# A change to a kernel

A Trainium2 kernel in raw Bass. Each change is traced through the code before it is run; then its result is given, and at the end why.

## The inputs

From the reference program:

~~~python
D_MODEL = 2048
BATCH = 1
SEQ = 256
DEPTH = 1
PLE_DIM = 256
MIX_WIDTH = D_MODEL
HG_KEY = 128
HG_VAL = 128
HG_WIDTH = MIX_WIDTH // 2
HG_HEADS = HG_WIDTH // HG_KEY
ATT_HEAD_DIM = 128
ATT_WIDTH = MIX_WIDTH - HG_WIDTH
ATT_HEADS = ATT_WIDTH // ATT_HEAD_DIM
DILATED_BRANCHES = ((128, 1), (512, 4), (2048, 16))
ATT_BLOCK = 128
CHUNK = 64
D_FF = 5632
CONV_WIDTH = 3
EPS = 1e-6
IN_SIZES = (HG_WIDTH, HG_WIDTH, HG_WIDTH, HG_WIDTH, ATT_WIDTH, ATT_WIDTH, ATT_WIDTH)
IN_COLS = sum(IN_SIZES)
MEM_LEN = 256
HEAD_DIM = 128
N_CONV_GROUPS = 4
CONV_W = N_CONV_GROUPS * HEAD_DIM
CONV_K = 31
N_FOX_HEADS = 8
FOX_W = N_FOX_HEADS * HEAD_DIM
N_MEM_HEADS = 4
MEM_W = N_MEM_HEADS * HEAD_DIM
MIX_W = CONV_W + FOX_W + MEM_W
Q_BLOCK = 128
FORGET_BIAS_INIT = 2.0
D_IN = 3 * CONV_W + 4 * FOX_W + N_FOX_HEADS + 2 * MEM_W
_drawn_inputs = setup_inputs
def setup_inputs(seed=0):
    out = dict(first_inputs(seed))
    for name, value in second_inputs(seed + 1).items():
        if name != "x":
            out[name + "_2"] = value
    return out
def setup_inputs(seed=0):
    import zlib
    import numpy as np
    out = dict(_drawn_inputs(seed))
    spreads = {}
    factors = {'conv_b': 3.489,
     'mem_2': 3.391,
     'norm_g_2': 4.972,
     'mem_norm_g_2': 8.0,
     'b_f_2': 64.0,
     'conv_b_2': 39.043,
     'conv_ln_g_2': 42.152,
     'conv_ln_b_2': 171.871,
     'w_mem_kv_2': 3.228}
    for name, (base, spread) in spreads.items():
        noise = np.random.default_rng([zlib.crc32(name.encode()), seed]).standard_normal(out[name].shape)
        drawn = base * np.exp(spread * noise) if base else spread * noise
        out[name] = __import__('jax').numpy.asarray(drawn.astype(out[name].dtype))
    for name, factor in factors.items():
        out[name] = (out[name] * factor).astype(out[name].dtype)
    return out
~~~

## The kernel

This version passes the check below. Parts that the changes do not touch are left out, as marked.

~~~python
from contextlib import ExitStack
import numpy as np
import concourse.bass as bass
from concourse import mybir
F32 = mybir.dt.float32
F32R = mybir.dt.float32r
BF16 = mybir.dt.bfloat16
U8 = mybir.dt.uint8
ALU = mybir.AluOpType
ACT = mybir.ActivationFunctionType
AX_X = mybir.AxisListType.X
P = 128
T = 256
# ... lines 14 to 51 left out
TILES_OUT = KT - 4
TOKEN_CELLS = (KT - TILES_OUT) * P
OUT_PARTS = 3
# ... lines 55 to 79 left out
def build(nc, a, out):
    with ExitStack() as ctx:
# ... lines 82 to 89 left out
        def over(name, region_at, offset, shape, dt=F32):
            return nc.alloc_sbuf_tensor_at(name, shape, dt, offset=region_at + offset)
# ... lines 92 to 113 left out
        cols = sb("cols", [P, 32])
        dummy = sb("dummy", [P, 8])
        x_col = dummy[:, 4:6]
# ... lines 117 to 119 left out
        mult = sb("mult", [P, 3 * P], BF16)
# ... lines 121 to 127 left out
        big_at = at[0]
        big = sb("big", [P, FT, 2 * T], F32R)
        KB = 1024
# ... lines 131 to 176 left out
        mixed = over("mixed", big_at, 64 * KB, [P, KT, T])
        sq1 = over("sq1", big_at, 80 * KB, [P, T])
        mem_again = over("mem_again", big_at, 48 * KB, [P, KT, T])
        first_up = over("first_up", big_at, 82 * KB, [P, 2, T])
        y = over("y", a_at, 0, [P, KT, T])
        p_raw = over("p_raw", a_at, 20 * KB, [P, 2, T])
        sq2 = over("sq2", a_at, 22 * KB, [P, T])
        y_sq = over("y_sq", a_at, 23 * KB, [P, T])
        xs_p = act_a[:, 8:10, :]
        xs_h = big[:, 0:KT, :]
        pe_out = over("pe_out", big_at, 32 * KB, [P, KT, T])
        pg_x = over("pg_x", big_at, 48 * KB, [P, 2, T])
        pg_s = over("pg_s", big_at, 50 * KB, [P, 2, T])
        ahead = over("ahead", big_at, 56 * KB, [P, BW])
        xs_y = big[:, 0:KT, :]
        xs_cv = big[:, 40:44, :]
        w2 = [32 * KB]
        def work2(name, shape):
            t = over(name, big_at, w2[0], shape)
            w2[0] += (int(np.prod(shape[1:])) * 4 + 31) // 32 * 32
            assert w2[0] <= 80 * KB
# ... lines 198 to 206 left out
        wfg_rows = over("wfg_rows", big_at, w2[0], [P, KT, P // 4])
# ... lines 208 to 223 left out
        fox_bias = work2("fox_bias", [P, 3 * P])
        c_wide = over("c_wide", big_at, 24 * KB, [P, HEADS, T])
        sq4 = work2("sq4", [P, 2, T])
        sq3 = sq4[:, 0, :]
        y_parts = (slice(0, 4), slice(4, 8), slice(8, 10), slice(10, 12), slice(12, 14), slice(14, 16))
        h4 = over("h4", a_at, 0, [P, TILES_OUT, T])
        token_sum = over("token_sum", a_at, 12 * KB, [P, TOKEN_CELLS])
        token_sq = over("token_sq", a_at, 14 * KB, [P, TOKEN_CELLS])
# ... lines 232 to 238 stand in the diff
        ps_sc = ctx.enter_context(nc.psum_tensor("ps_sc", [P, 2 * T], F32))
        ps_t = ctx.enter_context(nc.psum_tensor("ps_t", [P, 2 * T], F32))
        bank_a = ctx.enter_context(nc.psum_tensor("bank_a", [P, 2 * T], F32))
        ps_a, ps_cross = bank_a[:, 0:T], bank_a[:, T:T + P]
        bank_b = ctx.enter_context(nc.psum_tensor("bank_b", [P, 2 * T], F32))
        ps_b = bank_b[:, 0:T]
        wide_banks = [ps_lev[:, b, :, :].rearrange("p a b -> p (a b)") for b in range(2)]
        first_outputs = [ps_lev[:, 0, 0, :], ps_lev[:, 1, 0, :], ps_b]
        gate_banks = [wide_banks[1], ps_sc[:, :], ps_t[:, :], wide_banks[1]]
        out_banks = [ps[:, 0, :], ps[:, 1, :], wide_banks[0], ps[:, 1, :]]
        whole_outputs = [ps_lev[:, 0, 0, :], ps_lev[:, 1, 0, :], ps_sc[:, 0:T], ps_t[:, 0:T]]
        tail_banks = [ps[:, 0, :], ps[:, 1, :], ps_t[:, :]]
        pair_banks = [*wide_banks, ps_sc[:, :], ps_t[:, :], bank_b[:, :], ps[:, 0, :], ps[:, 1, :]]
        S = {}
        def s(name):
            if name not in S:
                S[name] = sem(name)
# ... lines 256 to 267 stand in the diff
            return s(kind), n
        steps = {name: (kind, n * count) for kind, count, names in (
            ("square_added", KT, ("mixed_acc", "y_acc", "h3_acc", "h4_acc")),
            ("gain_put", KT, ("mixed_gain", "y_gain", "h4_gain")),
            ("residual_made", QUARTERS, ("h1_made", "h2_made")),
            ("tile_high", KT, ("xs_mem_hi", "xs_u_hi")),
            ("quarter_squared", QUARTERS, ("x_squared", "h1_sq")),
        ) for n, name in enumerate(names)}
# ... lines 276 to 288 left out
        def x_part(c):
            return slice(KT + c * KT * T // QUARTERS if c else 0, KT + (c + 1) * KT * T // QUARTERS)
        def x_pair(n):
            return slice(KT + 2 * n * T if n else 0, KT + 2 * (n + 1) * T)
# ... lines 293 to 300 left out
        def split_of(k):
            return next(n for n, (k0, k1) in enumerate(SPLITS) if k0 <= k < k1)
        def landings(i, per, start, j):
            return i * (16 * per // NS) + 16 * ((start + j) // NS + 1)
        def by_tile(t, first, tile, m, inner=1):
            return bass.AP(t.tensor, t.offset + first, [t.ap[0], (tile, 2), (2 * m, P // (2 * m)), (inner, m)])
# ... lines 307 to 310 left out
        def tail_part(c):
            return slice(c * TILES_OUT * P // OUT_PARTS, (c + 1) * TILES_OUT * P // OUT_PARTS)
        def quarter(c):
            return slice(c * KT // QUARTERS, (c + 1) * KT // QUARTERS)
# ... lines 315 to 323 left out
        def _(sp):
            def load(g, source, slot):
                if not (isinstance(g, int) and g <= FIRST):
                    sp.wait_ge(w_used, g - (NS - 1))
                width = source.shape[-1]
                sp.dma_start(stage[:, slot, 0:width], source).then_inc(w_landed[slot], 16)
            def load_run(start, count, source):
                n = count // NS
                with sp.Fori(0, n) as i:
# ... lines 333 to 336 left out
            def constant(dst, name, done="consts_in"):
                full = tuple(slice(None) for _ in dst.shape)
                sp.dma_start(dst[full], a[name]).then_inc(s(done), 16)
            for n, (k0, k1) in enumerate(CHUNKS):
                sp.dma_start(three[:, k0:k1, :, :], a["w_three"][:, k0:k1, :, :]).then_inc(chunk_landed(n), 16)
            load(3, a["w_a"][3 - FIRST], 3)
            load(4, a["w_a"][4 - FIRST], 0)
            sp.dma_start(vec[:, :], a["vec"]).then_inc(s("consts_in"), 16)
# ... lines 345 to 353 left out
            sp.wait_ge(s("mix_done"), HEADS)
            for c in range(2 * QUARTERS):
                load(G_OUT + NS + c, a["w_a"][G_OUT + NS + c - FIRST], (G_OUT + NS + c) % NS)
                if c >= QUARTERS:
                    part = x_part(c - QUARTERS)
                    sp.dma_start(x_in[:, part], a["xT"][:, part]).then_inc(s("later_in"), 16)
            load_run(G_OUT + 3 * NS, G_UP - G_OUT - 3 * NS, a["w_a"][G_OUT + 3 * NS - FIRST:G_UP - FIRST])
            load_run(G_UP, NS, a["w_a"][G_UP - FIRST:G_UP + NS - FIRST])
            sp.dma_start(mem_again[:, :, :], a["memT"]).then_inc(s("later_in"), 16)
            load_run(G_UP + NS, G_DOWN - G_UP - NS, a["w_a"][G_UP + NS - FIRST:G_DOWN - FIRST])
            load_run(G_DOWN, 4, a["w_down"][0:4])
            sp.wait_ge(w_used, G_DOWN)
            sp.dma_start(p_raw[:, :, :], a["pT"]).then_inc(s("side_in"), 16)
# ... lines 367 to 369 left out
            sp.wait_ge(w_hi, G_PG + 1)
            sp.dma_start(ahead[:, :], a["w_b"][G_AHEAD - G_PE]).then_inc(w_landed[G_AHEAD % NS], 16)
            load_run(G_AHEAD + 1, G_CONV + 3 - G_AHEAD, a["w_b"][G_AHEAD + 1 - G_PE:])
            sp.wait_ge(s("h3_ready"), KT)
            sp.dma_start(bias_fox, a["bias_fox"]).then_inc(s("fox_in"), 16)
            sp.dma_start(wfg[:, :, :], a["wfg"]).then_inc(s("fox_in"), 16)
            load_run(G_CONV + 4, G_FOX + 1 - G_CONV, a["w_b"][G_CONV + 4 - G_PE:])
            sp.wait_ge(*event("c_ready"))
            sp.dma_start(a["c_rows"], cc[:, :]).then_inc(s("fox_in"), 16)
            load(G_FOX + 5, a["w_b"][G_FOX + 5 - G_PE], (G_FOX + 5) % NS)
            sp.wait_ge(s("fox_in"), 3 * 16)
            sp.dma_start(c_wide[:, :, :], a["c_rows"].rearrange("(o h) t -> o h t", o=1).to_broadcast([P, HEADS, T])).then_inc(s("fox_in"), 16)
            load_run(G_FOX + 6, G_OUT2 + NS - G_FOX - 6, a["w_b"][G_FOX + 6 - G_PE:G_OUT2 + NS - G_PE])
            sp.dma_start(token_gain[:, :], a["g_tail"].to_broadcast([P, TOKEN_CELLS])).then_inc(s("side_in"), 16)
            load_run(G_OUT2 + NS, N_BLOCKS - G_OUT2 - NS, a["w_b"][G_OUT2 + NS - G_PE:])
            features = slice(0, TILES_OUT * P)
            sp.wait_ge(*event("out_0"))
# ... lines 387 to 399 stand in the diff
        def _(act):
            chain = Chain(act, scalar_step)
            link = chain.link
            def ahead_hi():
                act.wait_ge(w_landed[G_AHEAD % NS], landings(0, NS, G_AHEAD, 0))
                act.wait_ge(w_used, G_AHEAD - NS + 1)
                act.activation(whi[:, G_AHEAD % NS, :], ahead[:, :], ACT.Copy).then_inc(w_hi, 1)
            def hi(start, i, per, j, cells=KT):
                slot = (start + j) % NS
                act.wait_ge(w_landed[slot], landings(i, per, start, j))
                act.activation(whi[:, slot, 0:cells * P], stage[:, slot, 0:cells * P], ACT.Copy).then_inc(w_hi, 1)
            def hi_in_halves(g):
                slot = g % NS
                act.wait_ge(w_landed[slot], landings(0, NS, g, 0))
                act.activation(whi[:, slot, 0:BW // 2], stage[:, slot, 0:BW // 2], ACT.Copy).then_inc(s("part_hi"), 1)
                act.activation(whi[:, slot, BW // 2:], stage[:, slot, BW // 2:], ACT.Copy).then_inc(w_hi, 1)
            def evac(u, b, ahead=0, bank=None, blocks=1):
                act.wait_ge(w_used, u + ahead + 1)
                act.wait_ge(out_free, u + 1)
                act.activation(small[:, b, :], (ps[:, b, :] if bank is None else bank)[:, T:2 * T], ACT.Copy).then_inc(small_ready, blocks)
            def inverse_root(t, waits, done, tables=True):
# ... lines 421 to 424 left out
                act.activation(t, t, ACT.Exp, scale=-0.5).then_inc(done, 1)
            def root_tables():
                act.preload_act_table_set("natural_log_exp_and_others")
            def norm(t, name, sums):
                act.wait_ge(*event(name + "_summed"))
                link(act.activation(t, sums, ACT.Ln, scale=1.0 / D, bias=eps[:, 0:1]))
                act.activation(t, t, ACT.Exp, scale=-0.5).then_inc(event(name + "_norm")[0], 1)
            def split_hi(dst, src, done, scale=1.0):
                act.activation(dst, src, ACT.Copy, scale=scale).then_inc(step(done, 0)[0] if done in steps else s(done), 1)
# ... lines 434 to 437 left out
            act.activation(dummy[:, 1:2], dummy[:, 0:1], ACT.Copy).then_inc(small_ready, FIRST)
# ... lines 439 to 442 left out
            def x_tile_hi(c):
                await_x(act, c)
                act.activation(act_a[:, c, 0:T], h[:, c, :], ACT.Copy, scale=x_gain[:, c:c + 1]).then_inc(s("xs_x_hi"), 1)
            act.wait_ge(s("xg"), WHOLE)
            act.activation(act_a[:, quarter(0), 0:T], xg[:, :, :], ACT.Copy).then_inc(s("xs_x_hi"), 1)
            squared(0)
            for k0, k1 in SPLITS:
# ... lines 450 to 453 left out
                act.activation(three_hi[:, k0:k1, :, :], three[:, k0:k1, :, :], ACT.Copy).then_inc(s("part_hi"), 1)
# ... lines 455 to 457 left out
            act.activation(whi[:, 3, BW // 2:], stage[:, 3, BW // 2:], ACT.Copy).then_inc(s("part_hi"), 1)
            act.activation(whi[:, 3, 0:BW // 2], stage[:, 3, 0:BW // 2], ACT.Copy).then_inc(w_hi, FIRST + 1)
# ... lines 460 to 466 left out
            def attention_turned(n):
                wait(act, "p_turned", n + 1)
                act.activation(pT[:, :], ps_t[:, 0:3 * P], ACT.Copy).then_inc(s("pT_ready"), 1)
            def attention_out(n):
                wait(act, "att_out", n + 1)
                for half, order in ((slice(0, P), slice(0, P)), (slice(P, T), slice(T - 1, P - 1, -1))):
                    act.activation(xs_mix[:, bass.ds(HEADS + n, 1), half], ps_b[:, order].unsqueeze(1), ACT.Copy).then_inc(s("att_hi"), 1)
            def recurrence_out(n):
                wait(act, "o_done", 2 * n + 2)
                act.activation(xs_mix[:, bass.ds(n, 1), 0:T], osb[:, :].unsqueeze(1), ACT.Copy).then_inc(s("o_hi"), 1)
            def tanh(e, x, lin, done, i, scale=1.0):
                wait(act, lin, i + 1)
                act.activation(e[:, :], x[:, :], ACT.Tanh, scale=scale).then_inc(s(done), 1)
            def turned(dst, ready):
                act.wait_ge(s(ready), 1)
                act.activation(dst, ps_t[:, 0:T].rearrange("p (a b) -> p a b", a=2), ACT.Copy).then_inc(s("values_kept"), 1)
            def values_kept(i, u):
# ... lines 484 to 486 left out
                for t in range(2):
                    act.activation(values[:, t, :, :], ps_t[:, t * T:(t + 1) * T].rearrange("p (a b) -> p a b", a=2), ACT.Copy,
                                   scale=x_col[:, t:t + 1]).then_inc(s("values_kept"), 1)
            def attention_exp(i):
                wait(act, "att_max", i + 1)
                act.activation(sm[:, 0:P], sm[:, 0:P], ACT.Exp, bias=cols[:, 2:3]).then_inc(s("att_exp"), 1)
                act.activation(sm[:, P:3 * P], sm[:, P:3 * P], ACT.Exp, bias=cols[:, 3:4]).then_inc(s("att_exp"), 1)
            def cross(i):
                wait(act, "lev_ready", i * 5 + 5)
                act.activation(sT[:, P:2 * P], ps_cross, ACT.Copy).then_inc(s("cross_ready"), 1)
# ... lines 497 to 500 left out
            def first_head():
# ... lines 502 to 512 left out
                act.activation(x_col[:, :], ps_t[:, T:2 * T:P], ACT.Copy).then_inc(event("x_col")[0], 1)
# ... lines 514 to 518 left out
            def second_head():
# ... lines 520 to 525 left out
                act.activation(ones_r[:, :], ones[:, :], ACT.Copy).then_inc(event("ones_rounded")[0], 1)
# ... lines 527 to 542 left out
                act.wait_ge(*event("x_col"))
# ... lines 544 to 601 left out
            for j in range(4):
                act.wait_ge(w_used, U_OUT + j + 1)
                act.wait_ge(out_free, U_OUT + j + 1)
                act.activation(small[:, j % 2, :], out_banks[j][:, T:2 * T], ACT.Copy).then_inc(small_ready, 1)
# ... lines 606 to 631 left out
            def split_gated(pair):
                act.wait_ge(s("gv_done"), pair + 1)
                act.activation(big[:, bass.ds(pair, 1), 0:T], cy[:, 1:2, :], ACT.Copy).then_inc(s("xs_g_hi"), 1)
            def mlp_pairs(i, first=False, last=False):
                for q in range(2):
                    u = U_UP + 4 * i + 2 * q
                    pair = 2 * i + q
                    if first and not q:
                        hi(G_UP, 0, 4, 3)
                        for n, bank in enumerate(wide_banks):
                            act.wait_ge(w_used, u + n + 1)
                            act.wait_ge(out_free, u + n + 1)
                            act.activation(small[:, n, :], bank[:, T:2 * T], ACT.Copy).then_inc(small_ready, 1)
# ... lines 645 to 674 left out
            def down_pair(i, first=False, last=False):
                for j in range(8):
# ... lines 677 to 681 left out
                    if j % 4 == 3:
                        act.wait_ge(w_used, G_DOWN + 8 * i + j + 1)
                        act.wait_ge(out_free, U_DOWN + 2 * i + j // 4 + 1)
                        act.activation(small[:, j // 4, :], ps[:, j // 4, T:2 * T], ACT.Copy).then_inc(small_ready, 1)
# ... lines 686 to 697 left out
            def keep(pairs):
                for p in pairs:
                    o = 2 * p + 1
                    output_made(act, G_PE + o // 8, o % 8, 7, o // 8 * 7)
                    act.activation(pe_out[:, 2 * p:2 * p + 2, :], pair_banks[p % len(pair_banks)].rearrange("p (a b) -> p a b", a=2),
                                   ACT.Copy).then_inc(s("pe_kept"), 1)
            def split_h2(n):
                act.wait_ge(*step("h2_made", n + 1))
                act.activation(xs_h[:, y_parts[n], 0:T], h[:, y_parts[n], :], ACT.Copy).then_inc(s("xs_h_hi"), 1)
# ... lines 707 to 718 left out
            def split_h3(k):
                act.wait_ge(s("h3_ready"), k + 1)
                act.activation(act_a[:, bass.ds(k, 1), 0:T], h[:, bass.ds(k, 1), :], ACT.Copy,
                               scale=column("norm_g_2", k)).then_inc(s("xs_n_hi"), 1)
# ... lines 723 to 741 left out
            for n in range(GROUPS):
# ... lines 743 to 750 left out
                if n == GROUPS - 1:
                    root_tables()
                    act.wait_ge(*event("z_abs"))
                    act.activation(z1[:, :], z1[:, :], ACT.Exp, scale=-1.0).then_inc(event("z_exp")[0], 1)
                    act.wait_ge(*event("z_exp"))
                    act.activation(z1[:, :], z1[:, :], ACT.Ln, bias=1.0).then_inc(event("z_ln")[0], 1)
                act.wait_ge(s("cv_lin"), n + 1)
                act.activation(ce[:, :], cx[:, 1, :], ACT.Tanh, scale=0.5).then_inc(s("cv_sig"), 1)
                if n == 0:
                    hi(G_CONV, 0, 0, 4)
            def fox_turned(n):
                wait(act, "fp_turned", n + 1)
                act.activation(fpT[:, 0:3 * P], ps_t[:, 0:3 * P], ACT.Copy).then_inc(s("fpT_ready"), 1)
            def fox_out(n):
                wait(act, "fo_done", n + 1)
                act.activation(xs_y[:, bass.ds(GROUPS + n, 1), 0:T], fo[:, :].unsqueeze(1), ACT.Copy).then_inc(s("fo_hi"), 1)
# ... lines 767 to 773 left out
            def tap_products(i, j):
# ... lines 775 to 777 left out
                for k in range(GROUPS):
                    act.activation(made[:, k:k + 1, :], upad[:, k:k + 1, bass.ds(4 * i + j, T)], ACT.Copy,
                                   scale=tap_column(4 * i + j, k)).then_inc(s("product_made"), 1)
# ... lines 781 to 794 left out
            def fox_values_kept(gr):
                act.wait_ge(w_used, fox_values_block(gr) + FOX_GROUP)
                wait(act, "fo_ready", gr * FOX_GROUP)
                act.wait_ge(*event("rcol_ready"))
                for t in range(2):
                    act.activation(fvfour[:, t, :], wide_banks[t], ACT.Copy, scale=cols[:, 28 + t:29 + t]).then_inc(s("fvtok_ready"), 1)
            def fox_head(i, before=None):
# ... lines 802 to 817 left out
                act.activation(fge[:, :], fgx[:, :], ACT.Tanh, scale=0.5).then_inc(s("fg_tanh"), 1)
                wait(act, "fox_max", i + 1)
                act.activation(fs[:, 0:P], fs[:, 0:P], ACT.Exp, bias=cols[:, 10:11], accum_out=cols[:, 12:13]).then_inc(s("fox_exp"), 1)
                act.activation(fs[:, P:3 * P], fs[:, P:3 * P], ACT.Exp, bias=cols[:, 11:12], accum_out=cols[:, 13:14]).then_inc(s("fox_exp"), 1)
# ... lines 822 to 826 left out
            def memory_turned(n):
                act.wait_ge(s("mp_turned"), n + 1)
                act.activation(fpT[:, :], ps_t[:, :], ACT.Copy).then_inc(s("mpT_ready"), 1)
            def memory_out(n):
                act.wait_ge(s("mo_done"), n + 1)
                act.activation(xs_y[:, GROUPS + HEADS + n, 0:T], fo[:, :], ACT.Copy).then_inc(s("mo_hi"), 1)
            for n in range(MEM_HEADS):
# ... lines 834 to 843 left out
                for t in range(2):
                    act.activation(fs[:, t * T:t * T + T], ps_sc[:, t * T:t * T + T], ACT.Exp, bias=cols[:, 20 + t:21 + t],
                                   accum_out=cols[:, 22 + t:23 + t]).then_inc(s("mem_exp"), 1)
                act.wait_ge(s("mg_lin"), n + 1)
                act.activation(fge[:, :], fgx[:, :], ACT.Tanh, scale=0.5).then_inc(s("mg_tanh"), 1)
                act.wait_ge(s("mv_turned"), n + 1)
                act.activation(fvtok[:, :, :], ps_b.rearrange("p (a b) -> p a b", a=2), ACT.Copy).then_inc(s("mvtok_ready"), 1)
            act.wait_ge(s("cl_ready"), GROUPS)
            act.activation(usq[:, :, :], uc[:, :, :], ACT.Tanh, scale=0.5).then_inc(event("cl_sig")[0], 1)
            for k in range(GROUPS):
# ... lines 854 to 857 left out
                if k == 0:
                    act.wait_ge(*event("cs_ready"))
                    act.activation(xs_cv[:, :, 0:T], uc[:, :, :], ACT.Copy).then_inc(s("xs_cv_hi"), 1)
# ... lines 861 to 863 left out
                act.activation(usq[:, k, :], sg_c[:, k, :], ACT.Tanh, scale=0.5).then_inc(s("cg_sig"), 1)
# ... lines 865 to 874 left out
            act.wait_ge(*event("rest_turned"))
            act.activation(token_rest[:, :], bank_b[:, :], ACT.Copy).then_inc(event("rest_kept")[0], 1)
            def token_root_made(half, src):
                one = slice(half, half + 1)
                squares = act.activation(token_sq[:, :], src, ACT.Square, accum_out=cols[:, 2 + half:3 + half])
                if half:
                    squares.then_inc(event("squared_1")[0], 1)
                    act.wait_ge(*event("squared_1"))
                else:
                    link(squares)
                act.wait_ge(*event("base_ready"))
# ... lines 886 to 901 stand in the diff
            link = chain.link
            def lo(start, i, per, j, cells=KT):
                dve.wait_ge(w_hi, i * per + (start + j + 1))
                slot = (start + j) % NS
                part = slice(0, cells * P)
                dve.tensor_tensor(wlo[:, slot, part], stage[:, slot, part], whi[:, slot, part].bitcast(F32),
                                  ALU.subtract).then_inc(w_lo, 1)
            def ahead_lo():
# ... lines 910 to 986 left out
            middle, half, ex = cols[:, 16:24], cols[:, 24:32], cols[:, 8:16]
# ... lines 988 to 1009 left out
            def attention_split(n):
                wait(dve, "att_hi", 2 * n + 2)
                for half, order, low in ((slice(0, P), slice(0, P), slice(T, T + P)),
                                         (slice(P, T), slice(T - 1, P - 1, -1), slice(T + P, 2 * T))):
                    dve.tensor_tensor(xs_mix[:, bass.ds(HEADS + n, 1), low], ps_b[:, order].unsqueeze(1),
                                      xs_mix[:, bass.ds(HEADS + n, 1), half].bitcast(F32), ALU.subtract).then_inc(s("att_split"), 1)
# ... lines 1016 to 1050 left out
            def attention_max(i):
# ... lines 1052 to 1056 left out
                dve.tensor_scalar(cols[:, 2:4], cols[:, 0:2], -1.0, None, ALU.mult).then_inc(s("att_max"), 1)
            def attention_weights(i):
# ... lines 1059 to 1063 left out
                dve.tensor_scalar(sm[:, 0:P], sm[:, 0:P], cols[:, 6:7], None, ALU.mult).then_inc(s("p_ready"), 1)
                dve.tensor_scalar(sm[:, P:3 * P], sm[:, P:3 * P], cols[:, 7:8], None, ALU.mult).then_inc(s("p_ready"), 1)
# ... lines 1066 to 1356 left out
            def logits_added():
                dve.wait_ge(*event("fl_parts"))
                dve.tensor_copy(fs[:, 0:T], ps_t[:, 0:T]).then_inc(event("fl_added")[0], 1)
            def logits_bent():
# ... lines 1361 to 1364 left out
                dve.tensor_tensor(z1[:, :], zf[:, :], z1[:, :], ALU.max).then_inc(event("z_abs")[0], 1)
                link(dve.tensor_scalar(zf[:, :], zf[:, :], 0.0, None, ALU.min))
            for n in range(GROUPS):
# ... lines 1368 to 1384 left out
                if n == 1:
# ... lines 1386 to 1388 left out
                    dve.tensor_tensor(wfg_rows[:, :, 0:HEADS], wfg[:, :, :],
                                      column("norm_g_2", 0, KT).unsqueeze(2).to_broadcast([P, KT, HEADS]),
                                      ALU.mult).then_inc(event("wfg_ready")[0], 1)
# ... lines 1392 to 1397 left out
            def forget_gate():
                dve.wait_ge(*event("z_ln"))
                link(dve.tensor_tensor(z2[:, :], z1[:, :], zf[:, :], ALU.subtract))
                dve.tensor_tensor_scan(cc[:, :], one8[:, :], z2[:, :], 0.0, ALU.mult, ALU.add).then_inc(event("c_ready")[0], 1)
# ... lines 1402 to 1409 left out
            def fox_values(gr, before=None):
                for j in range(FOX_GROUP):
                    lo(fox_values_block(gr) + j + 3, 0, 0, 0)
                    if gr == 0 and j == 0:
                        dve.wait_ge(*event("rstd_turned"))
                        dve.tensor_copy(cols[:, 28:30], bank_b[:, 0:T:P]).then_inc(event("rcol_ready")[0], 1)
# ... lines 1416 to 1419 left out
            def fox_head(i, before=None):
# ... lines 1421 to 1439 left out
                dve.tensor_scalar(cols[:, 10:12], cols[:, 8:10], -1.0, None, ALU.mult).then_inc(s("fox_max"), 1)
# ... lines 1441 to 1443 left out
                dve.tensor_scalar(fs[:, 0:P], fs[:, 0:P], cols[:, 14:15], None, ALU.mult).then_inc(s("fp_ready"), 1)
                dve.tensor_scalar(fs[:, P:3 * P], fs[:, P:3 * P], cols[:, 15:16], None, ALU.mult).then_inc(s("fp_ready"), 1)
# ... lines 1446 to 1464 left out
            for n in range(MEM_HEADS):
                u = U_MEM + 2 * n
                if n == 3:
                    dve.wait_ge(*event("usq_summed"))
# ... lines 1469 to 1476 left out
                dve.tensor_scalar(cols[:, 20:22], cols[:, 18:20], -1.0, None, ALU.mult).then_inc(s("mem_max"), 1)
# ... lines 1478 to 1486 left out
                if n == 1:
# ... lines 1488 to 1490 left out
                    dve.tensor_tensor(usq[:, :, :], uc[:, :, :], uc[:, :, :], ALU.mult).then_inc(event("usq_ready")[0], 1)
# ... lines 1492 to 1496 left out
            dve.wait_ge(*event("cl_sig"))
            dve.scalar_tensor_tensor(out=uc[:, :, :], in0=usq[:, :, :], scalar=1.0, in1=uc[:, :, :],
                                     op0=ALU.add, op1=ALU.mult).then_inc(event("cs_ready")[0], 1)
# ... lines 1500 to 1524 left out
            def out2(i, j, ahead):
# ... lines 1526 to 1531 left out
                dve.tensor_tensor(h4[:, bass.ds(k, 1), :], tmp[:, j % 2:j % 2 + 1, :], h[:, bass.ds(k, 1), :],
# ... lines 1533 to 1537 left out
            dve.wait_ge(*event("rest_turned"))
            dve.tensor_scalar(cols[:, 0:2], ps_a[:, 0:2], 1.0 / D, EPS, ALU.mult, ALU.add).then_inc(event("base_ready")[0], 1)
            def first_tokens_scaled():
                dve.wait_ge(*event("spread_0"))
                n = TILES_OUT // OUT_PARTS
                by = ps_sc[:, 0:P].unsqueeze(1).to_broadcast([P, n, P])
                for c in range(OUT_PARTS):
                    made = o_out[:, 0, tail_part(c)].rearrange("p (k t) -> p k t", t=P)
# ... lines 1546 to 1564 stand in the diff
            chain = Chain(pool, pool_step)
            link = chain.link
            def decays(i):
                wait(pool, "fk_ready", i + 1)
                wait(pool, "q_ready", i + 1)
                wait(pool, "lev_ready", i * 5)
                for L in range(LEVELS):
                    m = 2 ** L
# ... lines 1573 to 1609 left out
            def token_norm(i, first=False):
                for q in range(4):
# ... lines 1612 to 1614 left out
                    src = first_up[:, q, :] if first and q < 2 else tmp[:, q % 2, :]
                    pool.tensor_tensor(upb[:, q % 2, 2:T + 2], src, rstd[:, :], ALU.mult).then_inc(s("up_ready"), 1)
# ... lines 1617 to 1644 left out
            def add_tap(i, j):
                made = (sg_c, usq)[j % 2]
                for half in range(2):
                    pair = slice(2 * half, 2 * half + 2)
                    pool.wait_ge(s("product_made"), i * 16 + 4 * j + 2 * half + 2)
                    if not (isinstance(i, int) and j == 1):
                        pool.wait_ge(s("product_added"), i * 8 + 2 * (j - 1) + half - 1)
# ... lines 1652 to 1669 left out
            pool.wait_ge(*event("usq_ready"))
# ... lines 1671 to 1673 left out
            squares_and_gain(TILES_OUT, lambda i: h4[:, bass.ds(i, 1), :], sq4[:, 0:1, :],
                             lambda i: pool.wait_ge(s("h4_ready"), i + 1), "h4", "final_g")
        @block.tensor
        def _(pe):
# ... lines 1678 to 1699 left out
            def turn(dst, src, done, inc=1):
                ins = pe.transpose(dst, src, ident[:, :])
                if inc:
                    ins.then_inc(s(done), 1)
# ... lines 1704 to 1771 left out
            def token_values(start, i, n):
# ... lines 1773 to 1776 left out
                for c in range(KT // 2):
                    k, cell = n * KT // 2 + c, slice(c * T, (c + 1) * T)
                    for t in range(2):
                        half = ps_t[:, t * T:(t + 1) * T]
# ... lines 1781 to 1799 left out
            def attention_value_turned():
                pe.wait_ge(s("av_ready"), 1)
                pe.wait_ge(s("values_kept"), 1)
                pe.wait_ge(*event("x_col"))
# ... lines 1804 to 1851 left out
            def second_head():
# ... lines 1853 to 1869 left out
                pe.wait_ge(*event("ones_rounded"))
# ... lines 1871 to 1906 left out
            first, half = 5, 11
# ... lines 1908 to 1973 left out
            def parts(g, outs, last, per, xs, pairs_from=None):
                pe.wait_ge(w_lo, g + 1)
                for o in outs:
                    if pairs_from is None:
                        place = whole_outputs[o]
                    else:
# ... lines 1980 to 1984 left out
                        place = pair_place(pairs_from + o)
# ... lines 1986 to 2024 left out
            for j in range(2, 2 * GROUPS):
                whole(G_CONV, 0, 0, j, U_CONV + j, j % 2, act_a)
                if j == 2 * GROUPS - 3:
                    pe.wait_ge(*event("wfg_ready"))
# ... lines 2029 to 2032 left out
                if j == 2 * GROUPS - 2:
                    pe.wait_ge(*event("fl_added"))
# ... lines 2035 to 2094 left out
            for n in range(MEM_HEADS):
# ... lines 2096 to 2110 left out
                turn(ps_b[:, 0:P], mkv[:, MEM_HEADS + n, 0:P], None, 0)
                turn(ps_b[:, P:T], mkv[:, MEM_HEADS + n, P:T], "mv_turned")
                if n == 0:
                    column_sums(ps_lev[:, 0, 0, :], [sg_c[:, 2, :]], lambda n: event("uc_sum"), "uc_summed")
                if n == 2:
                    column_sums(ps_lev[:, 1, 0, :], [usq[:, 0, :]], lambda n: event("usq_sum"), "usq_summed")
# ... lines 2117 to 2131 left out
            def tokens(j, half, last=False, part=range(KT // 4)):
                slot = (G_OUT2 + TILES_OUT + j) % NS
                pe.wait_ge(w_lo, G_OUT2 + TILES_OUT + j + 1)
                for c in part:
                    k = j * (KT // 4) + c
                    cell = slice(c * TOKEN_CELLS, (c + 1) * TOKEN_CELLS)
                    x_hi, x_lo = xs_y[:, k, half * P:(half + 1) * P], xs_y[:, k, T + half * P:T + (half + 1) * P]
                    pe.matmul(wide_banks[half], x_hi, whi[:, slot, cell], start=k == 0, stop=False)
                    pe.matmul(wide_banks[half], x_hi, wlo[:, slot, cell], start=False, stop=False)
                    ins = pe.matmul(wide_banks[half], x_lo, whi[:, slot, cell], start=False, stop=k == KT - 1)
                if last:
                    ins.then_inc(event(f"tokens_{half}")[0], 1)
            def root_spread():
                pe.wait_ge(*event("root_0"))
                pe.matmul(ps_sc[:, 0:P], cols[:, 6:7].to_broadcast([P, P]), ident[:, :], start=True, stop=True).then_inc(event("spread_0")[0], 1)
# ... lines 2147 to 2149 left out
            pe.wait_ge(*step("h4_acc", TILES_OUT))
            for half in range(2):
                pe.matmul(ps_a[:, half:half + 1], acc[:, half * P:(half + 1) * P], ones[:, 0:1], start=True, stop=True)
            for n in range(KT - TILES_OUT):
                pe.matmul(wide_banks[1][:, n * P:(n + 1) * P], h[:, TILES_OUT + n, P:T], ident[:, :], start=False, stop=False)
            for n in range(KT - TILES_OUT - 1):
                turn(bank_b[:, n * P:(n + 1) * P], h[:, TILES_OUT + n, 0:P], None, 0)
            turn(bank_b[:, 3 * P:], h[:, KT - 1, 0:P], "summed")
            tokens(2, 0)
            tokens(3, 0, last=True)
            tokens(1, 1)
            tokens(2, 1, part=range(2))
            root_spread()
            tokens(2, 1, part=range(2, 4))
# ... lines 2164 to 2173 stand in the diff
    f32, b16 = np.float32, mybir.dt.np(BF16)
    get = {n: np.asarray(x) for n, x in inputs.items()}
    def features(x):
        return np.ascontiguousarray(x.T.reshape(-1, P, x.shape[0]).transpose(1, 0, 2))
    def vector(x):
        return x.reshape(-1, P).T
    def blocks(w):
        k, n = w.shape
# ... lines 2182 to 2207 left out
    last = get["w_out_2"][0][:, TILES_OUT * P:].reshape(4, KT // 4, P, TOKEN_CELLS).transpose(0, 2, 1, 3).reshape(4, P, BW)
    w_b = np.concatenate([w_pe, blocks(get["w_pg"][0]), conv, fox, mem, blocks(cv_g), pw, blocks(get["w_out_2"][0][:, :TILES_OUT * P]), last])
# ... lines 2210 to 2252 left out
    first = np.concatenate([tiles, got[0, :, TILES_OUT * P:]], axis=1)
    return np.ascontiguousarray(np.concatenate([first, got[1]], axis=0)).reshape(1, T, D)
~~~

## The check

Each version is built for the chip and then run in the instruction-level simulator with its race detector on. The run must end, and the outputs must be finite and agree with the reference within bounds. A version can fail by a data race, a semaphore race, a deadlock, NaN or inf, wrong values, a read of memory that it has not written, or a refusal by the build. The simulator fills memory that was never written with NaN and refuses most reads of bytes that still belong to an earlier tile.

## Change 1, to the kernel above

~~~diff
--- before.py
+++ after.py
@@ -232,7 +232,7 @@
         o_out = over("o_out", a_at, 16 * KB, [P, 2, D])
         token_gain = over("token_gain", big_at, 80 * KB, [P, TOKEN_CELLS])
         token_rest = over("token_rest", big_at, 82 * KB, [P, TOKEN_CELLS])
-        token_gained = over("token_gained", big_at, 84 * KB, [P, 2, TOKEN_CELLS])
+        token_gained = over("token_gained", big_at, 84 * KB, [P, TOKEN_CELLS])
         assert at[0] <= nc.sbuf_top, at[0] - nc.sbuf_top
         ps = ctx.enter_context(nc.psum_tensor("ps", [P, 2, 2 * T], F32))
         ps_lev = ctx.enter_context(nc.psum_tensor("ps_lev", [P, 2, 2, T], F32))
@@ -256,12 +256,12 @@
             return S[name]
         once = {name: (kind, n + 1) for kind, names in (
             ("summed", ("x_summed", "x_turned", "mixed_summed", "h1_summed", "mem_summed", "y_summed", "h3_summed", "fl_parts", "fl_ready", "rstd_turned", "uc_summed",
-                        "usq_summed", "rest_turned", "tokens_0", "spread_0", "tokens_1", "part_turned_2", "part_turned_0", "part_turned_1")),
+                        "usq_summed", "rest_turned", "tokens_0", "spread_0", "tokens_1", "halves_turned", "part_turned_1")),
             ("mean_square", ("uc_ms",)),
             ("normed", ("x_norm", "mixed_norm", "h1_norm", "mem_norm", "y_norm", "h3_norm", "uc_norm")),
             ("squares_added", ("mem_sum", "uc_sum", "usq_sum")),
-            ("vector_made", ("x_halved", "h1_halved", "wfg_ready", "fl_added", "z_abs", "c_ready", "rcol_ready", "usq_ready", "cs_ready", "base_ready", "token_summed", "gained_0", "gained_1")),
-            ("scalar_made", ("x_col", "ones_rounded", "z_exp", "z_ln", "cl_sig", "rest_kept", "root_0", "out_0", "squared_1", "root_1", "part_out_2", "out_1")),
+            ("vector_made", ("x_halved", "h1_halved", "wfg_ready", "fl_added", "z_abs", "c_ready", "rcol_ready", "usq_ready", "cs_ready", "base_ready", "token_summed", "gained_0")),
+            ("scalar_made", ("x_col", "ones_rounded", "z_exp", "z_ln", "cl_sig", "rest_kept", "root_0", "out_0", "squared_1", "root_1", "part_out_2", "part_out_0", "part_out_1")),
         ) for n, name in enumerate(names)}
         def event(name):
             kind, n = once[name]
@@ -387,13 +387,13 @@
             sp.dma_start(out[0][:, TILES_OUT * P:], o_out[:, 0, TILES_OUT * P:]).then_inc(s("out_done"), 16)
             sp.wait_ge(s("o_ready"), OUT_PARTS)
             sp.dma_start(out[0][:, features], o_out[:, 0, features]).then_inc(s("out_done"), 16)
-            sp.wait_ge(*event("part_out_2"))
-            sp.dma_start(out[1][:, tail_part(2)], o_out[:, 1, tail_part(2)]).then_inc(s("out_done"), 16)
-            sp.wait_ge(s("o_ready"), OUT_PARTS + 1)
-            sp.dma_start(out[1][:, tail_part(0)], o_out[:, 1, tail_part(0)]).then_inc(s("out_done"), 16)
-            sp.wait_ge(*event("out_1"))
+            for n, c in enumerate((2, 0)):
+                sp.wait_ge(s("o_ready"), OUT_PARTS + n + 1)
+                sp.wait_ge(*event(f"part_out_{c}"))
+                sp.dma_start(out[1][:, tail_part(c)], o_out[:, 1, tail_part(c)]).then_inc(s("out_done"), 16)
+            sp.wait_ge(s("o_ready"), OUT_PARTS + 3)
             sp.dma_start(out[1][:, TILES_OUT * P:], o_out[:, 1, TILES_OUT * P:]).then_inc(s("out_done"), 16)
-            sp.wait_ge(s("o_ready"), OUT_PARTS + 2)
+            sp.wait_ge(*event("part_out_1"))
             sp.dma_start(out[1][:, tail_part(1)], o_out[:, 1, tail_part(1)]).then_inc(s("out_done"), 16)
             sp.wait_ge(s("out_done"), (3 + OUT_PARTS) * 16)
         @block.scalar
@@ -886,16 +886,21 @@
                 link(act.activation(cols[:, 4 + half:5 + half], cols[:, 2 + half:3 + half], ACT.Ln, scale=1.0 / D, bias=cols[:, one]))
                 act.activation(cols[:, 6 + half:7 + half], cols[:, 4 + half:5 + half], ACT.Exp, scale=-0.5).then_inc(event(f"root_{half}")[0], 1)
                 act.wait_ge(*event(f"root_{half}"))
-                if half:
-                    act.wait_ge(*event("part_turned_2"))
-                    act.activation(o_out[:, 1, tail_part(2)], tail_banks[2], ACT.Copy, scale=cols[:, 7:8]).then_inc(event("part_out_2")[0], 1)
-                act.wait_ge(*event(f"gained_{half}"))
-                act.activation(o_out[:, half, TILES_OUT * P:], token_gained[:, half, :], ACT.Copy,
-                               scale=cols[:, 6 + half:7 + half]).then_inc(event(f"out_{half}")[0], 1)
+            def last_part_made(c, columns, src):
+                first = tail_part(c).start
+                act.activation(o_out[:, 1, first + columns.start:first + columns.stop], src, ACT.Copy,
+                               scale=cols[:, 7:8]).then_inc(event(f"part_out_{c}")[0], 1)
             act.wait_ge(*event("token_summed"))
             token_root_made(0, token_sum[:, :])
+            act.wait_ge(*event("gained_0"))
+            act.activation(o_out[:, 0, TILES_OUT * P:], token_gained[:, :], ACT.Copy, scale=cols[:, 6:7]).then_inc(event("out_0")[0], 1)
             act.wait_ge(*event("tokens_1"))
             token_root_made(1, wide_banks[1])
+            act.wait_ge(*event("halves_turned"))
+            last_part_made(2, slice(T, 2 * T), tail_banks[1][:, 0:T])
+            last_part_made(0, slice(T, 2 * T), tail_banks[1][:, T:2 * T])
+            act.wait_ge(*event("part_turned_1"))
+            last_part_made(1, slice(0, 2 * T), tail_banks[2])
         @block.vector
         def _(dve):
             chain = Chain(dve, vector_step)
@@ -1546,19 +1551,21 @@
                     dve.tensor_tensor(made, h4[:, c * n:(c + 1) * n, 0:P], by, ALU.mult).then_inc(s("o_ready"), 1)
             def last_tokens_scaled():
                 dve.wait_ge(*event("root_1"))
-                for c in range(OUT_PARTS - 1):
-                    dve.wait_ge(*event(f"part_turned_{c}"))
-                    dve.tensor_scalar(o_out[:, 1, tail_part(c)], tail_banks[c], cols[:, 7:8], None, ALU.mult).then_inc(s("o_ready"), 1)
+                dve.wait_ge(*event("halves_turned"))
+                for n, c in enumerate((2, 0)):
+                    first = tail_part(c).start
+                    dve.tensor_scalar(o_out[:, 1, first:first + T], tail_banks[0][:, n * T:(n + 1) * T], cols[:, 7:8], None,
+                                      ALU.mult).then_inc(s("o_ready"), 1)
+                dve.scalar_tensor_tensor(out=o_out[:, 1, TILES_OUT * P:], in0=wide_banks[1], scalar=cols[:, 7:8], in1=token_gain[:, :],
+                                         op0=ALU.mult, op1=ALU.mult).then_inc(s("o_ready"), 1)
             dve.wait_ge(s("side_in"), 2 * 16)
             dve.wait_ge(*event("rest_kept"))
             dve.wait_ge(*event("tokens_0"))
             dve.tensor_tensor(token_sum[:, :], wide_banks[0], token_rest[:, :], ALU.add).then_inc(event("token_summed")[0], 1)
             dve.wait_ge(*event("token_summed"))
-            dve.tensor_tensor(token_gained[:, 0, :], token_sum[:, :], token_gain[:, :], ALU.mult).then_inc(event("gained_0")[0], 1)
+            dve.tensor_tensor(token_gained[:, :], token_sum[:, :], token_gain[:, :], ALU.mult).then_inc(event("gained_0")[0], 1)
             dve.wait_ge(*step("h4_gain", TILES_OUT))
             first_tokens_scaled()
-            dve.wait_ge(*event("squared_1"))
-            dve.tensor_tensor(token_gained[:, 1, :], wide_banks[1], token_gain[:, :], ALU.mult).then_inc(event("gained_1")[0], 1)
             last_tokens_scaled()
         @block.gpsimd
         def _(pool):
@@ -2164,10 +2171,12 @@
             tokens(3, 1, last=True)
             pe.wait_ge(*step("h4_gain", TILES_OUT))
             n = TILES_OUT // OUT_PARTS
-            for c in (2, 0, 1):
-                for k in range(n - 1):
-                    turn(tail_banks[c][:, k * P:(k + 1) * P], h4[:, c * n + k, P:T], None, 0)
-                turn(tail_banks[c][:, (n - 1) * P:], h4[:, c * n + n - 1, P:T], "summed")
+            for m, c in enumerate((2, 0)):
+                for k in range(n):
+                    place = tail_banks[k // 2][:, (2 * m + k % 2) * P:(2 * m + k % 2 + 1) * P]
+                    turn(place, h4[:, c * n + k, P:T], "summed", m and k == n - 1)
+            for k in range(n):
+                turn(tail_banks[2][:, k * P:(k + 1) * P], h4[:, n + k, P:T], "summed", k == n - 1)
 def kernel(**inputs):
     import concourse.bacc as bacc
     from concourse.bass_utils import run_bass_kernel_spmd
~~~

### Trace

1. The hunks in order, with T=256, P=128, KT=16, TILES_OUT=12, OUT_PARTS=3 and TOKEN_CELLS=512:
- `token_gained` shrinks from [P,2,512] to [P,512] at big_at+84 KB.
- `once`: `summed` ends `tokens_1`, `halves_turned`, `part_turned_1`. `vector_made` loses `gained_1`. `scalar_made` ends `root_1`, `part_out_2`, `part_out_0`, `part_out_1`, without `out_1`.
- SP: the row-1 stores wait on `o_ready` 4, 5, 6 and on the `part_out_*` events.
- ACT: half 0's gain product moves out of `token_root_made`. After root 1, ACT writes the upper halves of parts 2 and 0, and all of part 1.
- DVE: writes the lower halves of parts 2 and 0, then the last 512 features with one `scalar_tensor_tensor`. The `squared_1` wait and the `gained_1` product go.
- PE: transposes of parts 2 and 0 are spread over `tail_banks[0]` and `[1]`. Part 1 goes to `tail_banks[2]`, which is `ps_t`.

2. PE loop, n=4. m=0, c=2: k=0,1 put h4 tiles 8,9 in bank 0 columns 0:256, and k=2,3 put tiles 10,11 in bank 1 columns 0:256. m=1, c=0: tiles 0,1 go to bank 0 columns 256:512 and tiles 2,3 to bank 1 columns 256:512. The last loop puts tiles 4..7 in `ps_t` 0:512, matching c=1.
The increment argument `m and k == n - 1` is 0 for every m=0 trip, and for m=1 is False, False, False, True. `if inc` therefore fires once, and `then_inc(s(done), 1)` adds one. The final loop fires at k=3.

3. Do the `summed` numbers still fit? After `tokens_1` PE adds exactly two, in the order `halves_turned`, `part_turned_1`, which is the order of the tuple. Matmuls complete in program order, as the Trainium skill's TensorE page states, so the increment on the last of the eight transposes covers the seven before it.

4. Do the transposes disturb one another's has_written state? Each is a complete write, with no partial sum held in banks `ps[:,0]`, `ps[:,1]` or `ps_t`. Clearing bits keeps the data, so earlier columns survive.
The row-1 token sums lie in `wide_banks[1]`, a bank of `ps_lev`, which no transpose here names.

5. Is a tail bank overwritten before its old reader finishes? The same three banks were written after the same wait, `pe.wait_ge(*step("h4_gain", TILES_OUT))`. Only the order of the banks changes, with no wait between them. `h4_gain` 12 follows Pool's `h4_ready` waits, and Pool's `h4_ready` follows the DVE evacuations that consume `small`. The full out2 body is left out. The new order drops no wait that stood ahead of a bank.

6. `scalar_made` in ACT order: `root_0` in the first call, then `out_0`, then `squared_1`, `root_1`, then `part_out_2`, `part_out_0`, `part_out_1`. The tuple has the same order. `vector_made` ends `base_ready`, `token_summed`, `gained_0`, and DVE increments in that order. The removed `gained_1` was last, so no earlier number shifts.

7. Output mapping. DVE n=0, c=2: first=1024, columns 1024:1280 from bank 0 0:256 (tiles 8,9), correct. n=1, c=0: columns 0:256 from bank 0 256:512 (tiles 0,1), correct. ACT c=2: 1024+256 to 1024+512 from bank 1 0:256 (tiles 10,11). ACT c=0: 256:512 from bank 1 256:512 (tiles 2,3). ACT c=1: 512:1024 from `ps_t` (tiles 4..7). Together with 1536:2048 from DVE the row is covered once, with no overlap.

8. Bank collisions, since ACT and DVE now run side by side after `halves_turned`. ACT reads `ps[:,1]`, then `ps_t`. DVE reads `ps[:,0]`, then `wide_banks[1]`. PE meanwhile writes `ps_t`. ACT enters `ps_t` only after `event("part_turned_1")`. `ps` is [P,2,512] fp32, so its two indices are separate 2 KiB banks.
Can the DVE read of `wide_banks[1]` meet ACT's Square on it, now that the `squared_1` wait is gone? `dve.wait_ge(*event("root_1"))` stands ahead, a higher count on the same ACT semaphore, and ACT itself waits on `squared_1` before the later steps. The Square is complete. PE's last write there is `tokens_1`, below `halves_turned`, which DVE also waits for.

9. Operands. `scalar_tensor_tensor` takes one PSUM tensor, one SBUF tensor and a [P,1] fp32 pointer in SBUF, which keeps to the limit of one PSUM tensor input. Its result is x·rstd·gain, the old product with the multiplications reordered. Two SBUF tensor inputs do not occur. `token_gain` has landed by `side_in` 32, waited for earlier on DVE. `cols[:,7:8]` is written by the Exp that raises `root_1`, and both readers wait for it; ACT does so at the end of `token_root_made`.

10. `token_gained[:, :]` is written once by DVE (`gained_0`) and read by ACT after that event. The half-1 slice has no reader left in the printed code. ACT scales by `cols[:,6:7]`, ready after the `root_0` wait.

11. SP. `o_ready` gets 3 from `first_tokens_scaled`, then 4 (part 2 low), 5 (part 0 low), 6 (rest). Trip n=0 waits 4 and `part_out_2`; n=1 waits 5 and `part_out_0`; the rest waits 6; part 1 waits `part_out_1`. All `o_ready` increments come from one in-order DVE queue. Six stores add 96 to `out_done`, equal to (3+3)*16.

12. A cycle? DVE makes `token_summed` and `gained_0`. ACT makes `root_0`, then `out_0`. PE's `root_spread` needs only `root_0`, then makes `spread_0` and `tokens_1`. DVE's `first_tokens_scaled` needs `spread_0` and Pool's gain. ACT needs `tokens_1` for `root_1`, and no longer waits on DVE after that. PE's transposes wait on neither `first_tokens_scaled` nor `root_1`. Every edge points forward.

13. Do the new writes to `o_out` hit live bytes? It spans a_at+16 to 32 KB. `h4`, `token_sum` and `token_sq` end at 16 KB. The writes to row 1 start after `root_1`, no earlier than before.

14. Weighing: no fault was found. The riskiest new access is DVE's direct read of `wide_banks[1]` beside ACT's work, closed by `dve.wait_ge(*event("root_1"))`, with ACT's later reads in other banks. The forecast is that the version passes.

Verdict before the run: it passes the check (chance of passing: 93 in 100).

### Result

The version passed the check.

## Why change 1 passed

A near version failed with a data race:

~~~text
PsumBankConflict: PSUM bank conflict (core 0): DVE READ(ps_t) and the earlier Activation READ(ps_t) both use PSUM bank 5, partitions 0-31, and nothing orders them: the earlier instruction is Activation instruction #1214 and engine DVE is only synchronized with Activation instructions through #1213.
Prior Instruction I-2555 : ACT Activation wait:S[summed]>=17 out=[dt.float32@o_out_150_set+3328:[[4096, 128], [1, 256]]] in=[dt.float32@ps_t_set+256:[[512, 128], [1, 256]], 0, dt.float32@cols_65_set+7:[[32, 128], [1, 1]], 0] func=ActivationFunctionType.Copy  update:S[scalar_made]++1
[cut]
~~~

From that version to this one (the hunks that bear on the fault; 2 others are left out):

~~~diff
--- before.py
+++ after.py
@@ -887,8 +887,7 @@
                 act.activation(cols[:, 6 + half:7 + half], cols[:, 4 + half:5 + half], ACT.Exp, scale=-0.5).then_inc(event(f"root_{half}")[0], 1)
                 act.wait_ge(*event(f"root_{half}"))
-            def last_part_made(c, columns):
-                act.wait_ge(*event(f"part_turned_{c}"))
+            def last_part_made(c, columns, src):
                 first = tail_part(c).start
-                act.activation(o_out[:, 1, first + columns.start:first + columns.stop], tail_banks[c][:, columns], ACT.Copy,
+                act.activation(o_out[:, 1, first + columns.start:first + columns.stop], src, ACT.Copy,
                                scale=cols[:, 7:8]).then_inc(event(f"part_out_{c}")[0], 1)
             act.wait_ge(*event("token_summed"))
@@ -1551,8 +1552,8 @@
             def last_tokens_scaled():
                 dve.wait_ge(*event("root_1"))
-                for c in (2, 0):
-                    dve.wait_ge(*event(f"part_turned_{c}"))
+                dve.wait_ge(*event("halves_turned"))
+                for n, c in enumerate((2, 0)):
                     first = tail_part(c).start
-                    dve.tensor_scalar(o_out[:, 1, first:first + T], tail_banks[c][:, 0:T], cols[:, 7:8], None,
+                    dve.tensor_scalar(o_out[:, 1, first:first + T], tail_banks[0][:, n * T:(n + 1) * T], cols[:, 7:8], None,
                                       ALU.mult).then_inc(s("o_ready"), 1)
                 dve.scalar_tensor_tensor(out=o_out[:, 1, TILES_OUT * P:], in0=wide_banks[1], scalar=cols[:, 7:8], in1=token_gain[:, :],
@@ -2171,8 +2172,10 @@
             pe.wait_ge(*step("h4_gain", TILES_OUT))
             n = TILES_OUT // OUT_PARTS
-            for c in (2, 0, 1):
-                for k in range(n - 1):
-                    turn(tail_banks[c][:, k * P:(k + 1) * P], h4[:, c * n + k, P:T], None, 0)
-                turn(tail_banks[c][:, (n - 1) * P:], h4[:, c * n + n - 1, P:T], "summed")
+            for m, c in enumerate((2, 0)):
+                for k in range(n):
+                    place = tail_banks[k // 2][:, (2 * m + k % 2) * P:(2 * m + k % 2 + 1) * P]
+                    turn(place, h4[:, c * n + k, P:T], "summed", m and k == n - 1)
+            for k in range(n):
+                turn(tail_banks[2][:, k * P:(k + 1) * P], h4[:, n + k, P:T], "summed", k == n - 1)
 def kernel(**inputs):
     import concourse.bacc as bacc
~~~

The easiest break is two engines draining one PSUM bank at once, since ACT and DVE share the row-1 work. PE now places tiles by `tail_banks[k // 2]`, so both lower halves of parts 2 and 0 fill `tail_banks[0]` and both upper halves fill `tail_banks[1]`. DVE reads only `tail_banks[0][:, n * T:(n + 1) * T]` and then `wide_banks[1]`. ACT reads `tail_banks[1]` and, after `part_turned_1`, `tail_banks[2]`, which is `ps_t`. ACT's Square on `wide_banks[1]` is finished before DVE's read, because `root_1` stands above `squared_1` on `scalar_made`.

The near version split the banks of parts 2 and 0 by columns: ACT read `tail_banks[c][:, columns]` with columns 256:512, and DVE read `tail_banks[c][:, 0:T]`. Its message names ACT's read of `ps_t` at +256, written to `o_out` at +3328 = 2048 + 1024 + 256, the upper half of part 2. It waits for `summed` 17, which is `part_turned_2` there. The unnamed DVE partner is likely the `tensor_scalar` of part 2. Disjoint columns do not help. The message applies the rule by bank and partitions, and the Trainium skill's PSUM page says the same, reads against reads included.

The trace in hindsight. The forecast was right. Step 8 decided it: it gave ACT and DVE separate banks and ordered the `wide_banks[1]` read behind `root_1`. Recounted: `halves_turned` is 17 and `part_turned_1` is 18 on `summed`; `o_ready` reaches 6; six stores make 96. Step 5 rested on left-out lines: the increment of `h4_ready` and most of `out2` are not printed, so the release of the tail banks by their earlier readers was inferred. The pass settles that doubt for the checker only; no run on a chip is shown.

To carry over. When a change lets ACT and DVE drain PSUM results side by side, list the bank and partitions of each read, not its columns. Two unordered reads by different engines, such as ACT and DVE, of one bank in the same 32-partition quadrant conflict; the producer can place each engine's share in its own bank, as here, or a semaphore wait can order the two reads.
